# A change to a kernel

A Trainium2 kernel in raw Bass. Each change is traced through the code before it is run; then its result is given, and at the end why.

## The inputs

From the reference program:

~~~python
D_MODEL = 1024
BATCH = 1
SEQ = 128
DEPTH = 2
DEC_BATCH = 1
DEC_SEQ = 1024
PAST_LEN = 128
GRID_W = 64
HEAD_DIM = 64
ATT_HEADS = 8
ATT_KV_HEADS = 2
ATT_GROUP = ATT_HEADS // ATT_KV_HEADS
ATT_WIDTH = ATT_HEADS * HEAD_DIM
KV_WIDTH = ATT_KV_HEADS * HEAD_DIM
M_HEADS = 4
M_DIM = 64
M_WIDTH = M_HEADS * M_DIM
G_GROUPS = 4
G_WIDTH = D_MODEL - ATT_WIDTH - M_WIDTH
CHUNK = 128
Q_BLOCK = 128
D_FF = 4 * D_MODEL
ROPE_BASE = 10000.0
EPS = 1e-6
DEEPNORM_ALPHA = (2 * DEPTH) ** 0.25
DEEPNORM_BETA = (8 * DEPTH) ** -0.25
PROJ_SIZES = (ATT_WIDTH, KV_WIDTH, KV_WIDTH, M_WIDTH, M_WIDTH, M_WIDTH, M_WIDTH, 4 * M_HEADS, G_WIDTH, G_WIDTH)
PROJ_WIDTH = ATT_WIDTH + 2 * KV_WIDTH + 4 * M_WIDTH + 4 * M_HEADS + 2 * G_WIDTH
kernel_name = "hybrid_diffusion_prefix_step"
_drawn_inputs = setup_inputs
def setup_inputs(seed: int = 0) -> dict:
    key = jax.random.key(seed)
    ks = jax.random.split(key, 32)
    nrm = lambda k, shape, s: jax.random.normal(k, shape, jnp.float32) * s
    D = D_MODEL
    gate_off = jnp.array([0.0, 3.0, 0.0, 3.0], jnp.float32)[None, :, None]
    return {
        "x_prompt": nrm(ks[0], (BATCH, SEQ, D), 1.0),
        "x_sample": nrm(ks[1], (DEC_BATCH, DEC_SEQ, D), 1.0),
        "c": nrm(ks[2], (DEC_BATCH, D), 1.0),
        "cache_attn_k": nrm(ks[3], (DEC_BATCH, DEPTH, PAST_LEN, ATT_KV_HEADS, HEAD_DIM), 1.0),
        "cache_attn_v": nrm(ks[4], (DEC_BATCH, DEPTH, PAST_LEN, ATT_KV_HEADS, HEAD_DIM), 1.0),
        "state_mlstm_C": nrm(ks[5], (DEC_BATCH, DEPTH, 2, M_HEADS, M_DIM, M_DIM), 0.1),
        "state_mlstm_n": nrm(ks[6], (DEC_BATCH, DEPTH, 2, M_HEADS, M_DIM), 0.1),
        "state_mlstm_m": nrm(ks[7], (DEC_BATCH, DEPTH, 2, M_HEADS), 0.5),
        "c_ctx": nrm(ks[8], (D,), 1.0),
        "w_mod": nrm(ks[9], (DEPTH, D, 6 * D), 0.5 * D ** -0.5),
        "b_mod": nrm(ks[10], (DEPTH, 6 * D), 0.1),
        "w_in": nrm(ks[11], (DEPTH, D, PROJ_WIDTH), D ** -0.5),
        "q_norm_g": 1.0 + nrm(ks[12], (DEPTH, HEAD_DIM), 0.1),
        "k_norm_g": 1.0 + nrm(ks[13], (DEPTH, HEAD_DIM), 0.1),
        "mlstm_gate_b": gate_off + nrm(ks[14], (DEPTH, 4, M_HEADS), 0.3),
        "gmlp_ln_g": 1.0 + nrm(ks[15], (DEPTH, G_WIDTH), 0.1),
        "gmlp_ln_b": nrm(ks[16], (DEPTH, G_WIDTH), 0.02),
        "gmlp_ws": nrm(ks[17], (DEPTH, G_GROUPS, CHUNK, CHUNK), CHUNK ** -0.5),
        "gmlp_bs": 1.0 + nrm(ks[18], (DEPTH, G_GROUPS, CHUNK), 0.1),
        "w_out": nrm(ks[19], (DEPTH, D, D), DEEPNORM_BETA * D ** -0.5),
        "ln1_g": 1.0 + nrm(ks[20], (DEPTH, D), 0.1),
        "ln1_b": nrm(ks[21], (DEPTH, D), 0.02),
        "w_ff1": nrm(ks[22], (DEPTH, D, D_FF), D ** -0.5),
        "w_ff2": nrm(ks[23], (DEPTH, D_FF, D), DEEPNORM_BETA * D_FF ** -0.5),
        "ln2_g": 1.0 + nrm(ks[24], (DEPTH, D), 0.1),
        "ln2_b": nrm(ks[25], (DEPTH, D), 0.02),
    }
def setup_inputs(seed=0):
    import zlib
    import numpy as np
    out = dict(_drawn_inputs(seed))
    spreads = {}
    factors = {'cache_attn_k': 8.0,
     'cache_attn_v': 8.0,
     'state_mlstm_C': 8.0,
     'state_mlstm_n': 8.0,
     'state_mlstm_m': 8.0,
     'q_norm_g': 8.0,
     'gmlp_ln_g': 3.964,
     'gmlp_ln_b': 8.0,
     'gmlp_bs': 4.636}
    for name, (base, spread) in spreads.items():
        noise = np.random.default_rng([zlib.crc32(name.encode()), seed]).standard_normal(out[name].shape)
        drawn = base * np.exp(spread * noise) if base else spread * noise
        out[name] = jnp.asarray(drawn.astype(out[name].dtype))
    for name, factor in factors.items():
        out[name] = (out[name] * factor).astype(out[name].dtype)
    return out
~~~

## The kernel

This version passes the check below. Parts that the changes do not touch are left out, as marked.

~~~python
from contextlib import ExitStack
import numpy as np
import concourse.bass as bass
from concourse import mybir
ALU = mybir.AluOpType
ACT = mybir.ActivationFunctionType
AX = mybir.AxisListType
F32 = mybir.dt.float32
F32R = mybir.dt.float32r
P = 128
D = 1024
KT = D // P
SEQ = 128
DEC_SEQ = 1024
NS = DEC_SEQ // P
NT = NS + 1
TOK = NT * P
GRP = 3 * P
NL = 2
# ... lines 20 to 23 left out
FF = 4 * D
HC = 4 * P
NFF = FF // HC
W = 512
# ... lines 28 to 35 left out
G_IN, G_OUT, G_FF = 5, 2, 2 * NFF
GROUPS = G_IN + G_OUT + G_FF
RAW = 4
ROWS = 36
VE = HD + 1
PV = 2 * VE
# ... lines 42 to 50 left out
NSLOT = 11
NCH = 4
# ... lines 53 to 58 stand in the diff
        return [("w", n * SLOTS + j) for j in range(SLOTS)]
    out, m = [], NCH
    def chunks(n):
        nonlocal m
        n = min(n, CHUNKS - m)
        m += n
        return [("m", c * KT + k) for c in range(m - n, m) for k in range(KT)]
    for l in range(NL):
        for g in range(GROUPS):
# ... lines 68 to 75 stand in the diff
C_ID, C_MF, C_MB, C_BM, C_SEL, C_SELP = 0, 128, 256, 384, 514, 514 + 8
NCONST = C_SELP + 4 * 128
# ... lines 78 to 106 left out
def rope_tables():
# ... lines 108 to 110 left out
    out = np.zeros((DEC_SEQ, 2, HD), np.float32)
    for i, p in enumerate((pos // 64, pos % 64)):
        ang = (p.astype(np.float32)[:, None] * inv[None]).astype(np.float32)
        c, s = np.cos(ang), np.sin(ang)
        o = i * HD // 2
# ... lines 116 to 126 stand in the diff
        a_z = a_b + NT * ZW * 4
        a_a = a_z + NT * D * 4
        a_m = a_a + 2 * KT * TOK * 4
        a_end = 229344
        def region(start, end):
            free = [start]
            def place(name, shape, dt=F32, rows=P):
                t = nc.alloc_sbuf_tensor_at(name, [rows, *shape], dt, offset=free[0])
                free[0] += (int(np.prod(shape)) * 4 + 31) // 32 * 32
                assert free[0] <= end, (name, free[0] - end)
                return t
            return place
        put = region(a_w, a_b)
        w_hi = put("w_hi", [SLOTS, W], F32R)
        w_lo = put("w_lo", [SLOTS, W], F32R)
        w_raw = put("w_raw", [RAW, W])
        put = region(a_b, a_a)
# ... lines 144 to 146 left out
        put = region(a_a + KT * TOK * 4, a_m)
        modw += [put(f"modw{n}", [KT, W]) for n in range(2, NCH)]
        put = region(a_b, a_z)
        z = put("z", [NT, ZW])
        put = region(a_z, a_a)
        zq = put("zq", [NT, W])
        put = region(a_b, a_a)
        xr = put("xr", [NT * ZW + 256])
        put = region(a_b, a_a)
        xrr = put("xrr", [NT * ZW], F32R)
        put = region(a_z + 2 * D * 4, a_z + NT * W * 4)
        hf2 = put("hf2", [2, D])
        put = region(a_m + 6 * 512, a_m + 6 * 512 + 2 * TOK * 4)
# ... lines 160 to 165 stand in the diff
        sqr = put("sqr", [D])
        f_hi, f_lo, f_sq = [None] * 3, [None] * 3, [None] * 3
        put = region(a_z + NT * W * 4, a_a)
        f_hi[0], f_lo[0] = put("f_hi0", [TOK], F32R), put("f_lo0", [TOK], F32R)
        gate2 = put("gate2", [2, D])
        lcol2 = put("lcol2", [2, KT])
        put = region(a_z, a_z + NT * W * 4)
# ... lines 173 to 176 left out
        put = region(a_a, a_m)
        hi_f, lo_f = put("hi_f", [KT, TOK]), put("lo_f", [KT, TOK])
        put = region(a_a, a_m)
        put = region(a_a, a_m)
        hi = put("hi", [KT, TOK], F32R)
        lo = put("lo", [KT, TOK], F32R)
        put = region(a_z, a_a)
# ... lines 184 to 187 left out
        put = region(a_z, a_a)
# ... lines 189 to 208 left out
        put = region(a_hn, a_hn + 2080)
        selp = put("selp", [4, P])
        put = region(a_hn, a_hn + 4128)
        ktmp = put("ktmp", [5, HKV, HD])
        put = region(a_wt2, a_wt2 + 2 * MH * P * 4)
        kw = put("kw", [2, 256])
        kw2 = put("kw2", [2, 256])
        put = region(a_a, a_m)
# ... lines 217 to 225 left out
        put = region(a_a + 58368, a_m)
        kst2 = put("kst2", [HKV, 10 * P], F32R)
        qn = put("qn", [HQ * HD])
        put = region(a_m, a_end)
        ident = put("ident", [P])
# ... lines 231 to 235 left out
        modc = put("modc", [64])
        modr = put("modr", [P])
        modb = put("modb", [P])
        sc = put("sc", [KT, 2])
# ... lines 240 to 252 left out
        put = region(a_m + 4 * 512, a_m + 6 * 512)
        one_r = put("one_r", [P], F32R)
        ones = put("ones", [P])
        put = region(a_m + 6 * 512, a_m + 6 * 512 + 2 * TOK * 4)
# ... lines 257 to 262 left out
        put = region(a_m + 6 * 512, a_m + 6 * 512 + 2 * TOK * 4)
        qd = put("qd", [HQ, 2, HD])
        put = region(a_m + 6 * 512 + TOK * 4 + 2176, a_m + 6 * 512 + 2 * TOK * 4)
        kvt = put("kvt", [2, P])
        gq = put("gq", [2, HD])
        put = region(a_m + 6 * 512, a_m + 6 * 512 + 2 * TOK * 4)
        modb0 = put("modb0", [NCH, P])
# ... lines 270 to 275 stand in the diff
        names = """passed const_ld mk_done mod_b_ld mod_b0_ld mod_st mod_ready silu_e mod_ps mod_row mod_tp mod_col phase_end
            w_hi_done w_lo_done w_used
            xT_ps hf_done hi_done h_done row_ld
            z_ps z_done g_ps
            gr_done act_row dve_row abs_row kv_in kv_rs q_in q_rs rt_ps row_free ml_ld cs_ld ml_zero cs_ready
            u_v u_kw u_ps u_done m_st m_tp m_qk m_D m_S m_w m_sw m_num m_og m_fin st_out
            sp_out0 sp_out1 kva_ld kvb_ld zq_ld zq_rest gm_ld gm_vn gm_ps gm_done k_ones
            at_ld v_st kd_done kd_ps k_hi k_lo kv_out
# ... lines 284 to 290 stand in the diff
        mod_w_ld = [sem(f"mod_w_ld{j}") for j in range(NCH)]
        y_st = [sem(f"y_st{j}") for j in range(3)]
# ... lines 293 to 299 stand in the diff
        def x_halves(n):
# ... lines 301 to 325 left out
        def own(eng):
            eng.sem_inc(S["passed"], 1)
# ... lines 328 to 338 left out
        def walk(eng, L, step, between=None):
# ... lines 340 to 348 left out
            if between is not None:
                between(range(RAW, SLOTS))
# ... lines 351 to 353 left out
            return L * (GROUPS * SLOTS) + g * SLOTS + j
# ... lines 355 to 365 stand in the diff
            for j in js:
                act.wait_ge(w_ld[j % RAW], landed("w", slot(L, g, j)))
# ... lines 368 to 371 left out
                act.copy(w_hi[:, j, :], w_raw[:, j % RAW, :]).then_inc(S["w_hi_done"], 1)
        def split_lo(dve, L, g, js=range(SLOTS)):
            for j in js:
                dve.wait_ge(S["w_hi_done"], slot(L, g, j) + 1)
                dve.tensor_tensor(w_lo[:, j, :], w_raw[:, j % RAW, :], w_hi[:, j, :].bitcast(F32),
                                  ALU.subtract).then_inc(S["w_lo_done"], 1)
# ... lines 378 to 386 left out
        def _(sp):
            sp.dma_start(ident[:], consts[:, C_ID:C_ID + P]).then_inc(S["const_ld"], 16)
            sp.dma_start(maskt[:].rearrange("p a b -> p (a b)"), consts[:, C_MF:C_MF + 2 * P]).then_inc(S["const_ld"], 16)
            sp.dma_start(condt[:], cond).then_inc(S["const_ld"], 16)
            def mod_chunk(n):
                sp.dma_start(modw[n][:], w_mod[n]).then_inc(mod_w_ld[n], 16)
            for n in range(NCH - 1):
                mod_chunk(n)
            def x_rows(j):
                sp.dma_start(acc[:, 3 * j:3 * j + 3], x_in[3 * j:3 * j + 3].rearrange("t p d -> p t d")).then_inc(x_ld[j], 16)
            for i, (kind, n) in enumerate(RING):
# ... lines 398 to 400 left out
                if i == SLOTS:
                    x_rows(1)
# ... lines 403 to 409 stand in the diff
        def _(pool):
            pool.memset(half[:], -0.5)
            pool.sem_inc(S["h_done"], START)
            pool.sem_inc(S["sum_done"], START)
# ... lines 414 to 419 stand in the diff
                pool.dma_start(modb[:], b_mod[m]).then_inc(S["mod_b_ld"], 16)
            def gates_out(m):
                l, c = m // (3 * NCH), m % NCH
# ... lines 423 to 430 stand in the diff
                r = rs[:, t:t + 1]
                pool.wait_ge(S["ln_sq"], n + 1)
                pool.tensor_scalar(r, r, 1.0 / D, EPS, ALU.mult, ALU.add)
                pool.drain()
                ins = pool.tensor_tensor(r, r, half[:, 0:1], ALU.pow)
                if first:
                    pool.drain()
                    ins = pool.tensor_tensor(nbias[:, t:t + 1], r, nmean[:, t:t + 1], ALU.mult)
                ins.then_inc(S["ln_rstd"], 1)
            for L in range(NL):
                pool.dma_start(rcon[:], row_in[L]).then_inc(S["row_ld"], 16)
                if not L:
                    pool.wait_ge(S["mod_ps"], NCH * KT)
# ... lines 444 to 471 left out
                def states_out(d, h):
                    part = slice((h % 2) * HD, (h % 2) * HD + HD)
# ... lines 474 to 532 left out
                def residual_in():
# ... lines 534 to 536 left out
                    pool.dma_start(x_halves(0), (y_out if L else x_in).rearrange("t p d -> p t d")[:, :, 0:W]).then_inc(S["xa_ld"], 16)
                    pool.wait_ge(S["mod_st"], stored(L))
# ... lines 539 to 545 stand in the diff
                    pool.tensor_tensor(dg[:, n_, h], ident[:], nm[:, n_, h:h + 1].broadcast_to([P, P]),
                                       ALU.mult).then_inc(S["dg_done"], 1)
                def step(t, g, nk, pk, nn, prep):
                    G, E, B, A = counts(L, t, g)
                    def added(k):
                        pool.wait_ge(S["ex_done"], START + E + k + 1)
                        pool.wait_ge(S["sum_done"], START + A + k - 1) if k > 1 else pool.wait_ge(S["pv_done"], START + B - PASSES)
                        pool.tensor_tensor(psm[:, g], psm[:, g] if k > 1 else pr[:, 0], pr[:, k], ALU.add).then_inc(S["sum_done"], 1)
# ... lines 554 to 567 left out
                pool.dma_start(x_halves(1), xin[:, :, W:D]).then_inc(S["xb_ld"], 16)
                for k in range(2):
                    pool.dma_start(lnb[:, k], ln_gb[L, k].partition_broadcast(P)).then_inc(S["xb_ld"], 16)
                for t in range(NT):
                    deviation(2 * NT * L + t, t, True)
                own(pool)
                pool.dma_start(lcol2[:], ln_cols[L][:, 2:4]).then_inc(S["lc2_ld"], 16)
# ... lines 575 to 586 stand in the diff
                def store2(t):
                    pool.wait_ge(S["y_rdy"], NT * L + t + 1)
                    own(pool)
# ... lines 590 to 597 left out
            for j in range(3):
                pool.wait_ge(y_st[j], 16 * 3 * NL)
        @block.scalar
        def _(act):
# ... lines 602 to 655 left out
            def weights(L, n, d):
# ... lines 657 to 665 left out
                for h in range(MH):
                    ins = act.activation(wts[n % 2][:, d, h], ps[:, 3, h * P:(h + 1) * P], ACT.Exp,
                                         bias=cols[:, n, 0, d, h:h + 1])
                ins.then_inc(S["m_w"], 1)
            for L in range(NL):
# ... lines 671 to 745 left out
                def values_in():
# ... lines 747 to 750 left out
                    for v in range(HKV):
# ... lines 752 to 754 left out
                        ins = act.copy(vst[:, v, 9, 0:HD], z[:, 0, 3 * P + c:3 * P + c + HD])
# ... lines 756 to 801 left out
                for t in range(NT):
                    act.wait_ge(S["yT_ps"], NT * L + t + 1)
                    for k in range(2):
                        ins = act.copy(hi[:, 4 * k:4 * k + 4, t * P:(t + 1) * P],
# ... lines 806 to 823 left out
                def hidden(i, b):
                    n = 12 * (NFF * L + i) + b
                    g = b % 3
                    act.wait_ge(S["h_ps"], START + n + 1)
                    f = hidden_sq(b // 3, 3 * g, 3 * g + 3)
                    act.activation(f, ps[:, g, 0:GRP].rearrange("p (a b) -> p a b", b=P), ACT.Relu).then_inc(S["r_done"], 1)
                    act.drain()
                    act.activation(hidden_hi(b // 3, 3 * g, 3 * g + 3), f, ACT.Square).then_inc(S["fhi_done"], 1)
                def chunk(i):
# ... lines 833 to 837 left out
                    split_hi(act, L, 2 * i + 8, (S["h_ps"], START + 12 * (NFF * L + i) + 12), range(RAW, SLOTS))
                    hidden(i, 11)
# ... lines 840 to 845 stand in the diff
                    squares(n, t, x_row(t).rearrange("p a (b c) -> p a b c", c=P),
                            hi_f[:, :, t * P:(t + 1) * P].rearrange("p (a b) c -> p a b c", b=4))
                if L < NL - 1:
# ... lines 849 to 864 left out
        def _(dve):
# ... lines 866 to 874 left out
            dve.tensor_tensor(sc[:], sce[:], condt[:], ALU.mult).then_inc(S["mod_ready"], 1)
            def mod_rows(m, bank):
                dve.wait_ge(S["mod_ps"], KT * (m + 1))
                if m < NCH:
                    dve.wait_ge(S["mod_b0_ld"], 16)
                else:
                    dve.wait_ge(S["mod_b_ld"], 16 * (m - NCH + 1))
                if m:
                    before = [n for n in range(m) if kind_of(n) < 2]
                    dve.wait_ge(S["mod_tp"], len(before))
                    if kind_of(m - 1) == 2:
                        dve.wait_ge(S["mod_st"], 64 * (m - len(before)))
                own(dve)
                b = modb0[:, m] if m < NCH else modb
                for j in range(4):
# ... lines 890 to 901 stand in the diff
                        ins = dve.tensor_scalar(modc[:, o:o + 5:4], src, 1.0, None, ALU.add)
                ins.then_inc(S["mod_col"], 1)
# ... lines 904 to 908 left out
            def modulate1(L, t):
# ... lines 910 to 912 left out
                for kt in range(KT // 2):
                    ins = dve.tensor_scalar(hf[:, u, kt * P:(kt + 1) * P], ps[:, T_BANKS[t % 2][0], kt * P:(kt + 1) * P],
                                            col(L, 0, 1, kt, int(t < NS)), col(L, 0, 0, kt, int(t < NS)), ALU.mult, ALU.add)
                ins.then_inc(S["hf_done"], 1)
# ... lines 917 to 921 left out
            def b2(ap, n):
                return ap.unsqueeze(len(ap.shape)).broadcast_to([*ap.shape, n])
            def negated_mean(t, a, b):
                dve.drain()
                dve.tensor_scalar(nmean[:, t:t + 1], a, b, -1.0 / D, ALU.add, ALU.mult).then_inc(S["ln_mu"], 1)
            def normal(n, t, x, weights, done):
# ... lines 928 to 930 left out
                dve.wait_ge(S["ln_rstd"], n + 1)
                dve.scalar_tensor_tensor(x, x, rs[:, t:t + 1], w_row(weights, 1), ALU.mult, ALU.add).then_inc(done, 1)
            def modulate2(L, t):
# ... lines 934 to 936 left out
                for kt in range(KT // 2):
                    ins = dve.tensor_scalar(hf2[:, u, kt * P:(kt + 1) * P], ps[:, X_BANKS[u][0], kt * P:(kt + 1) * P],
                                            mixed(1, kt, int(t < NS)), mixed(0, kt, int(t < NS)), ALU.mult, ALU.add)
                ins.then_inc(S["hf_done"], 1)
            for L in range(NL):
                dve.drain()
                for t in range(NT) if not L else ():
                    modulate1(L, t)
                    if t:
# ... lines 946 to 960 stand in the diff
                dve.memset(r_r[:], 1.0)
# ... lines 962 to 1009 left out
                for a in range(3):
                    src = ps[:, 4 + a, 0:12 * ROWS].rearrange("p (b q r) -> p b q r", b=3, r=ROWS)
                    for d in range(2):
                        dve.tensor_copy(cols[:, 3 * a:3 * a + 3, :, d], src[:, :, :, 32 * d:32 * d + MH])
                for p_ in range(2):
                    dve.tensor_copy(dec[:, :, 0, p_], ps[:, 7, p_ * NT:p_ * NT + NS])
                    ins = dve.tensor_copy(dec[:, :, 1, p_], ps[:, 7, (2 + p_) * NT:(2 + p_) * NT + NS][:, ::-1])
# ... lines 1017 to 1019 left out
                def keys_w(n):
# ... lines 1021 to 1023 left out
                    for d in range(2):
                        ins = dve.scalar_tensor_tensor(kws[n % 2][:, d].rearrange("p (h e) -> p h e", e=HD),
# ... lines 1026 to 1028 left out
                def states(n, s_f, s_b):
                    dve.wait_ge(S["u_ps"], START + NT * L + n + 1)
                    for d, s_ in enumerate((s_f, s_b)):
                        for e in range(2):
                            a = slice(HD * e, HD * e + HD)
                            src = ps[a, 4 + 2 * (n % 2) + d, 0:2 * PV].rearrange("p (a b) -> p a b", b=PV)
                            ins = dve.tensor_copy(cs[a, s_, d], src[:, :, e * VE:(e + 1) * VE])
# ... lines 1036 to 1282 left out
                def y_low(t):
                    dve.wait_ge(S["y_hi"], NT * L + t + 1)
                    for k in range(2):
                        r = (slice(None), slice(4 * k, 4 * k + 4), slice(t * P, (t + 1) * P))
                        ins = dve.tensor_tensor(lo[r], ps[:, X_BANKS[t % 2][k], :].rearrange("p (a b) -> p a b", b=P),
                                                hi[r].bitcast(F32), ALU.subtract)
                    ins.then_inc(S["y_lo"], 1)
                def residual(n, t):
# ... lines 1291 to 1296 left out
                    dve.scalar_tensor_tensor(r, r, ALPHA, lnt[:, (n + t) % 2], ALU.mult, ALU.add,
                                             accum_out=mv[:, t, n:n + 1]).then_inc(S["xr_half"], 1)
                def mixed_columns(w, done, at):
# ... lines 1300 to 1306 left out
                    for g in range(2):
                        shift = modc[:, at:at + 16].rearrange("p (a b) -> p a b", b=8)[:, :, g * 4:g * 4 + 4]
                        ins = dve.tensor_tensor(q(mcol[:, 0, g]), q(mcol[:, 0, g]), shift, ALU.add)
# ... lines 1310 to 1343 left out
                def hidden(i, b):
# ... lines 1345 to 1347 left out
                    dve.wait_ge(S["fhi_done"], n + 1)
                    dve.tensor_tensor(f, f, f, ALU.mult)
                    dve.drain()
                    dve.tensor_tensor(l, f, h.bitcast(F32), ALU.subtract).then_inc(S["flo_done"], 1)
                def summed(i, s_, by_halves):
                    n = 18 * (NFF * L + i) + s_
                    t, h_ = output_blocks(by_halves)[s_]
                    dve.wait_ge(S["f_ps"], START + n + 1)
                    if not i and not s_:
                        dve.wait_ge(S["g2_ld"], 64 * (L + 1))
# ... lines 1358 to 1360 left out
                    if i < NFF - 1:
# ... lines 1362 to 1380 stand in the diff
                for i in range(NFF - 1):
# ... lines 1382 to 1389 stand in the diff
                    split_lo(dve, L, 2 * i + 9, range(RAW, SLOTS))
                    summed(i, 17, True)
                    dve.drain()
                chunk(NFF - 1)
                def modulate_next(t):
                    n, u = 2 * NT * (L + 1) + t, t % 2
                    dve.wait_ge(S["xT_ps"], n + 1)
                    for kt in range(KT // 2):
                        ins = dve.tensor_scalar(lo_row(t)[:, kt], ps[:, N_BANKS[u][0], kt * P:(kt + 1) * P],
                                                mixed(1, kt, int(t < NS)), mixed(0, kt, int(t < NS)), ALU.mult, ALU.add)
                    ins.then_inc(S["hf_done"], 1)
# ... lines 1401 to 1408 left out
                    dve.tensor_tensor(x_row(t), x_row(t), w_row(lnb2, 1), ALU.add).then_inc(S["y_rdy"], 1)
# ... lines 1410 to 1441 left out
        def _(pe):
# ... lines 1443 to 1448 left out
            def mod_slots(m, ks, bank):
                c = m % NCH
                if m and ks[0] == 0:
                    pe.wait_ge(S["mod_row"], m)
                for k in ks:
                    if m < NCH:
                        src = modw[m][:, k]
                        pe.wait_ge(mod_w_ld[m], 16)
                    else:
                        n = m * KT + k
                        src = w_raw[:, AT["m", n] % RAW]
                        pe.wait_ge(w_ld[AT["m", n] % RAW], landed("m", n))
                    for j in range(4):
# ... lines 1462 to 1473 stand in the diff
            def product(out, a_hi, a_lo, b_hi, b_lo, first, last, used=None):
# ... lines 1475 to 1479 left out
            def dense(L, g, t, bank, cols_, wait_w, last_tile, done):
                out = ps[:, bank, 0:cols_]
                a = slice(t * P, (t + 1) * P)
                for k in range(KT):
                    if wait_w:
                        pe.wait_ge(S["w_lo_done"], slot(L, g, k) + 1)
# ... lines 1486 to 1488 left out
            for L in range(NL):
                def first_turned(t):
                    if t % 3 == 0:
                        pe.wait_ge(x_ld[t // 3], 16)
                    if t == 1:
                        pe.wait_ge(S["mod_col"], NCH)
                    if t > 1:
                        pe.wait_ge(S["hi_done"], t - 1)
                    for k in range(KT):
                        mm = pe.transpose(ps[:, T_BANKS[t % 2][k // 4], (k % 4) * P:(k % 4 + 1) * P], acc[:, t, k * P:(k + 1) * P], ident[:])
# ... lines 1499 to 1504 stand in the diff
                            pe.wait_ge(S["w_lo_done"], slot(L, 0, k) + 1)
                        mm = product(ps[:, G_BANKS[L][g], 0:GRP], w_hi[:, k, 256:384], w_lo[:, k, 256:384], hi[:, k, a], lo[:, k, a],
# ... lines 1507 to 1511 left out
                else:
                    pe.wait_ge(S["f_acc"], START + 18 * NFF * L)
# ... lines 1514 to 1525 stand in the diff
                        return
                    n, w_ = (2, 4) if len(here) == 3 else (3, 3)
                    i, at = (t - 1) // n, (t - 1) % n * w_
                    if i < len(here):
                        mod_slots(NCH + here[i], range(at, min(at + w_, KT)), 3)
                    if 0 < i <= len(here) and at == 0 and kind_of(NCH + here[i - 1]) < 2:
                        mod_turn(NCH + here[i - 1], 2)
# ... lines 1533 to 1593 left out
                for c in range(G_IN):
                    for t in range(NT):
                        x = 9 * c + t
                        s_ = x - 27
                        bank = x % 2 if s_ < 0 else 1 if s_ < NT or not t else t % 2
                        if not (L or c):
                            if t == NT - 1:
# ... lines 1601 to 1608 stand in the diff
                            pe.wait_ge(S["gm_done"], NT * (L + 1))
                        dense(L, c, t, bank, W if c else 256, (c or not L) and t == 0, t == NT - 1, S["z_ps"])
# ... lines 1611 to 1620 stand in the diff
                        if c == 2 and t:
                            states(t - 1)
# ... lines 1623 to 1634 left out
                def keys_T(n):
                    src = keys_of(n) if n < NS else kvt[:, 0] if n == NS else keys_of(NS)
# ... lines 1637 to 1787 left out
                for t in range(NT):
                    pe.wait_ge(S["xr_half"], START + 18 * L + 9 + t - 2)
# ... lines 1790 to 1801 stand in the diff
                        if not i and not m and not ks[0]:
# ... lines 1803 to 1807 left out
                        if ks[0] == 0:
                            pe.wait_ge(S["r_done"], START + n - 2)
                        for k in ks:
                            if b == 0:
                                pe.wait_ge(S["w_lo_done"], slot(L, 2 * i + 7, k) + 1)
                            freed = b == 11 and k not in (0, KT // 2) or b == 9 and k == KT // 2
                            mm = product(ps[:, g, 0:GRP], w_hi[:, k, m * P:(m + 1) * P], w_lo[:, k, m * P:(m + 1) * P],
                                         hi[:, k, a], lo[:, k, a], k == 0, k == KT - 1, S["w_used"] if freed else None)
# ... lines 1816 to 1822 stand in the diff
                        n = 18 * (NFF * L + i) + s_
                        if s_ in (0, 6, 12):
                            pe.wait_ge(S["flo_done"], START + 12 * (NFF * L + i) + 10 + s_ // 6)
                        pe.wait_ge(S["f_acc"], START + n - 2)
                        for m in range(4):
                            if t == 0:
                                pe.wait_ge(S["w_lo_done"], slot(L, 2 * i + 8, 4 * hf_ + m) + 1)
# ... lines 1830 to 1832 left out
                                freed = t == NT - 1 and (m or hf_)
# ... lines 1834 to 1840 stand in the diff
                    pe.wait_ge(S["xn_done"], 2 * NT * L + NT + t + 1)
                    pe.wait_ge(S["r_done"], START + 12 * NFF * (L + 1))
                    pe.wait_ge(S["hi_done"], 2 * NT * (L + 1) + t - 1)
# ... lines 1844 to 1856 stand in the diff
           c_ctx, w_mod, b_mod, w_in, q_norm_g, k_norm_g, mlstm_gate_b, gmlp_ln_g, gmlp_ln_b, gmlp_ws, gmlp_bs,
           w_out, ln1_g, ln1_b, w_ff1, w_ff2, ln2_g, ln2_b):
    f = np.float32
    a = {k: np.asarray(v) for k, v in locals().items() if k != "f"}
    out = {}
    out["x_in"] = np.concatenate([a["x_sample"].reshape(NS, P, D), a["x_prompt"].reshape(1, P, D)])
    out["cond"] = np.stack([a["c_ctx"].reshape(KT, P), a["c"].reshape(KT, P)], -1).transpose(1, 0, 2)
# ... lines 1864 to 1874 stand in the diff
    first[:, :, 0:256] = ug
    for kind, at in ((0, 256), (2, 256 + 32), (1, 256 + 64), (3, 256 + 96)):
        first[:, :, at:at + MH] = gm[:, :, kind * MH:(kind + 1) * MH]
    slots = np.zeros((NL * GROUPS * SLOTS, P, W), f)
# ... lines 1879 to 1931 left out
~~~

## The check

Each version is built for the chip and then run in the instruction-level simulator with its race detector on. The run must end, and the outputs must be finite and agree with the reference within bounds. A version can fail by a data race, a semaphore race, a deadlock, NaN or inf, wrong values, a read of memory that it has not written, or a refusal by the build. The simulator fills memory that was never written with NaN and refuses most reads of bytes that still belong to an earlier tile.

## Change 1, to the kernel above

~~~diff
--- before.py
+++ after.py
@@ -53,6 +53,8 @@
 CHUNKS = NL * 3 * NCH
 HALVES = ((0, 1, 2, 3), (6, 7, 8, 9), (4, 5, 10, 11))
 Z_CHUNKS = {0: (0, 1, 2), 1: (3, 4), 2: (5, 6, 7)}
+M_ROWS = 3 * NCH
+TURNED_CHUNKS = range(G_IN + G_OUT + 2, G_IN + G_OUT + 2 + 3 * NCH, 2)
 FF_CHUNKS = 2
 def ring_order():
     def group(n):
@@ -68,8 +70,8 @@
             out += group(l * GROUPS + g)
             if l == 0 and g in Z_CHUNKS:
                 out += chunks(len(Z_CHUNKS[g]))
-            if l == 0 and g >= G_IN + G_OUT:
-                out += chunks(1)
+            if l == 0 and g in TURNED_CHUNKS:
+                out += chunks(2)
     return out
 RING = ring_order()
 AT = {e: i for i, e in enumerate(RING)}
@@ -116,11 +118,12 @@
         out[:, 0, o:o + n], out[:, 0, o + n:o + 2 * n] = c, c
         out[:, 1, o:o + n], out[:, 1, o + n:o + 2 * n] = -s, s
     return out.reshape(NS, P, 2, HD).transpose(1, 0, 2, 3)
-def build(nc, x_in, cond, w_mod, m_slots, b_mod, w_slots, consts, rope, cache_k, cache_v, state0, row_in,
+def build(nc, x_in, cond, w_mod, m_slots, b_mod, b_cols, w_slots, consts, rope, cache_k, cache_v, state0, row_in,
           qk_g, gln, ws_t, bs_t, ln_gb, ln_cols, y_out, k_out, v_out, c_out, n_out, m_out):
     zq_dram = nc.dram_tensor("zq_dram", (NT, P, W), F32, kind="Internal").ap()
     zk_dram = nc.dram_tensor("zk_dram", (NT, P, 2 * P), F32, kind="Internal").ap()
-    gate_dram = nc.dram_tensor("gate_dram", (NL, 2, 2, D), F32, kind="Internal").ap()
+    sc_dram = nc.dram_tensor("sc_dram", (D * 2,), F32, kind="Internal").ap()
+    gate_dram = nc.dram_tensor("gate_dram", (NL, 2, 2, 2, W), F32, kind="Internal").ap()
     with ExitStack() as ctx:
         a_w = 16512
         a_b = a_w + (2 * SLOTS + RAW) * W * 4
@@ -160,6 +163,8 @@
         lnb = put("lnb", [2, D])
         put = region(a_m + 6 * 512, a_m + 6 * 512 + 2 * TOK * 4)
         lnb2 = put("lnb2", [2, D])
+        put = region(a_m + 6 * 512, a_m + 6 * 512 + 2 * TOK * 4)
+        scb = put("scb", [D, 2])
         put = region(a_z + NT * W * 4, a_a)
         gate = put("gate", [2, D])
         lnt = put("lnt", [2, W])
@@ -270,6 +275,10 @@
         a_bias = a_m + 6 * 512 + 2 * TOK * 4 + 64 * 4 + P * 4
         put = region(a_bias, a_bias + P * 4)
         ss = put("ss", [NT, 11])
+        put = region(a_bias - P * 4, a_bias)
+        bcol = put("bcol", [CHUNKS - M_ROWS, 4])
+        put = region(a_bias + P * 4 + 2 * KT * 4, a_bias + P * 4 + 6 * KT * 4)
+        gcol = put("gcol", [4, 2, NCH])
         ps = ctx.enter_context(nc.psum_tensor("ps", [P, 8, 512], F32))
         def sem(name):
             return ctx.enter_context(nc.semaphore(name))
@@ -284,7 +293,7 @@
             qd_done q_ps q_hi_done q_lo_done s_ps mx_done dg_done st_ps ex_done sum_done pv_done mb_ps mb_done
             o_cp sm_cp ot_ps oy_done
             yT_ps y_hi y_lo o_out xr_half xa_ld xb_ld ln_ld xn_done xr_done lc_ld mc_done
-            h_ps r_done fhi_done flo_done f_ps f_acc ln_mu ln_sq ln_rstd y_rdy g2_ld lc2_ld""".split()
+            sc_st scb_ld bcol_ld mod_used mod_gate gate_tp gate_rows h_ps r_done fhi_done flo_done f_ps f_acc ln_mu ln_sq ln_rstd y_rdy g2_ld lc2_ld""".split()
         S = dict((n, sem(n)) for n in names)
         w_ld = [sem(f"w_ld{j}") for j in range(RAW)]
         x_ld = [sem(f"x_ld{j}") for j in range(3)]
@@ -293,7 +302,7 @@
         X_BANKS = ((3, 4), (5, 7))
         N_BANKS = ((0, 1), (2, 6))
         T_BANKS = ((4, 5), (6, 7))
-        G_BANKS = ((2, 3, 6), (4, 5, 6))
+        G_BANKS = ((2, 2, 2), (4, 5, 6))
         def x_half(t, n):
             o = t * ZW + n * (ZW - W)
             return xr[:, o:o + W]
@@ -355,11 +364,11 @@
         def landed(kind, n):
             return 16 * (AT[kind, n] // RAW + 1)
         def ff_chunks(l, i):
-            if l:
+            if l or not i:
                 return []
-            return [m for m in range(3 * NCH + FF_CHUNKS * i, 3 * NCH + FF_CHUNKS * (i + 1)) if m < CHUNKS]
+            return [m for m in range(M_ROWS + FF_CHUNKS * (i - 1), M_ROWS + FF_CHUNKS * i) if m < CHUNKS]
         def stored(l):
-            return 16 * 4 * NCH * (l + 1)
+            return 16 * 4 * NCH + 16 * l
         def kind_of(m):
             return m // NCH % 3
         def split_hi(act, L, g, prev, js=range(SLOTS)):
@@ -403,7 +412,12 @@
                     x_rows(2)
                 if i >= RAW:
                     before, k = RING[i - RAW]
-                    sp.wait_ge(S["w_lo_done" if before == "w" else "mod_ps"], k + 1)
+                    if before == "w":
+                        sp.wait_ge(S["w_lo_done"], k + 1)
+                    elif k < M_ROWS * KT:
+                        sp.wait_ge(S["mod_ps"], k + 1)
+                    else:
+                        sp.wait_ge(S["mod_used"], (k - M_ROWS * KT) // 2 + 1)
                 src = w_slots[n] if kind == "w" else m_slots[n - NCH * KT]
                 sp.dma_start(w_raw[:, i % RAW, :], src).then_inc(w_ld[i % RAW], 16)
         @block.gpsimd
@@ -414,6 +428,9 @@
             pool.dma_start(modb0[:], b_mod[0:NCH].rearrange("c p f -> p c f")).then_inc(S["mod_b0_ld"], 16)
             pool.wait_ge(S["mk_done"], 1)
             pool.memset(ones[:], 1.0)
+            pool.wait_ge(S["mod_ready"], 1)
+            own(pool)
+            pool.dma_start(sc_dram.rearrange("(p k) -> p k", p=P), sc[:].rearrange("p k c -> p (k c)")).then_inc(S["sc_st"], 16)
             def bias_of(m):
                 if m > NCH:
                     pool.wait_ge(S["mod_row"], m)
@@ -423,8 +440,8 @@
                 pool.wait_ge(S["mod_row"], m + 1)
                 own(pool)
                 for j in range(4):
-                    o = (j % 2) * W + c * P
-                    pool.dma_start(gate_dram[l, j // 2, :, o:o + P], modr[32 * j:32 * j + 2, :]).then_inc(S["mod_st"], 16)
+                    o = c * P
+                    pool.dma_start(gate_dram[l, j // 2, j % 2, :, o:o + P], modr[32 * j:32 * j + 2, :]).then_inc(S["mod_st"], 16)
             def power(ap):
                 return pool.tensor_tensor(ap, ap, half[:, 0:ap.shape[1]], ALU.pow)
             def deviation(n, t, first):
@@ -539,7 +556,7 @@
                     for g in range(2):
                         for n in range(2):
                             pool.dma_start(gate[:, g, n * W:(n + 1) * W],
-                                           gate_dram[L, 0, g, n * W:(n + 1) * W].partition_broadcast(P)).then_inc(S["xa_ld"], 16)
+                                           gate_dram[L, 0, n, g].partition_broadcast(P)).then_inc(S["xa_ld"], 16)
                 def diagonal(G, g, h):
                     pool.wait_ge(S["mx_done"], START + HG * (G + 1) + h + 1)
                     n_ = 1 - g
@@ -575,12 +592,17 @@
                 for g in range(2):
                     for n in range(2):
                         pool.dma_start(gate2[:, g, n * W:(n + 1) * W],
-                                       gate_dram[L, 1, g, n * W:(n + 1) * W].partition_broadcast(P)).then_inc(S["g2_ld"], 16)
-                for m in range(3 * NCH, CHUNKS) if L == 0 else ():
-                    bias_of(m)
-                    if kind_of(m) == 2:
-                        gates_out(m)
+                                       gate_dram[L, 1, n, g].partition_broadcast(P)).then_inc(S["g2_ld"], 16)
                 pool.wait_ge(S["xr_done"], NT * (L + 1))
+                if L == 0:
+                    pool.wait_ge(S["sc_st"], 16)
+                    own(pool)
+                    pool.dma_start(bcol[:].rearrange("p a b -> p (a b)"), b_cols).then_inc(S["bcol_ld"], 16)
+                    pool.dma_start(scb[:].rearrange("p d c -> p (d c)"), sc_dram.partition_broadcast(P)).then_inc(S["scb_ld"], 16)
+                    pool.wait_ge(S["gate_rows"], 1)
+                    own(pool)
+                    pool.dma_start(gate_dram[1].rearrange("k n g (c p) -> (k n g c) p", p=P), modr[0:32, :]).then_inc(S["mod_st"], 16)
+                    pool.wait_ge(S["mod_used"], (CHUNKS - M_ROWS) * 4)
                 own(pool)
                 for k in range(2):
                     pool.dma_start(lnb2[:, k], ln_gb[L, 2 + k].partition_broadcast(P)).then_inc(S["ln_ld"], 16)
@@ -840,6 +862,11 @@
                 for i in range(NFF - 1):
                     chunk(i)
                     split_hi(act, L, 2 * i + 9, (S["f_ps"], START + 18 * (NFF * L + i) + 18))
+                if L < NL - 1:
+                    act.wait_ge(S["gate_tp"], 1)
+                    act.wait_ge(S["mod_st"], stored(0))
+                    own(act)
+                    act.copy(modr[0:32, :], ps[0:32, 6, 0:P]).then_inc(S["gate_rows"], 1)
                 chunk(NFF - 1)
                 def squares2(t):
                     n = 2 * NT * L + NT + t
@@ -890,12 +917,12 @@
                     r = slice(32 * j, 32 * j + 2)
                     ins = dve.tensor_tensor(modr[r, :], ps[r, bank, m % NCH * P:(m % NCH + 1) * P], b[r, :], ALU.add)
                 ins.then_inc(S["mod_row"], 1)
-            def mod_columns(m, bank):
+            def mod_columns(m, bank, at=0):
                 k, c = kind_of(m), m % NCH
                 dve.wait_ge(S["mod_tp"], len([n for n in range(m + 1) if kind_of(n) < 2]))
                 for j in range(4):
                     o = 32 * k + 8 * j + c
-                    src = ps[:, bank, 32 * j:32 * j + 2]
+                    src = ps[:, bank, at + 32 * j:at + 32 * j + 2]
                     if j < 2:
                         ins = dve.tensor_copy(modc[:, o:o + 5:4], src)
                     else:
@@ -946,15 +973,18 @@
                         low(2 * NT * L + t - 1, t - 1, hf[:, (t - 1) % 3])
                     else:
                         split_lo(dve, 0, 0, range(RAW, SLOTS))
+                    if t in (4, 6, 8):
+                        if t > 4:
+                            mod_columns(NCH + t // 2 - 3, 2, GRP)
+                        mod_rows(NCH + t // 2 - 2, 3)
                 if not L:
                     low(2 * NT * L + NS, NS, hf[:, NS % 3])
+                    mod_columns(NCH + 2, 2, GRP)
                 def modulation(c, part):
                     for i in Z_CHUNKS.get(c, ())[part:part + 1] if L == 0 else ():
                         mod_rows(NCH + i, 3)
                         if kind_of(NCH + i) < 2:
                             mod_columns(NCH + i, 2)
-                for part in range(3):
-                    modulation(0, part)
                 split_lo(dve, L, 1)
                 dve.wait_ge(S["gr_done"], 3 * L + 3)
                 dve.scalar_tensor_tensor(r_b[:], rf[:], -1.0, rf[:], ALU.mult, ALU.max).then_inc(S["abs_row"], 1)
@@ -1362,19 +1392,49 @@
                         dve.tensor_tensor(a, a, f, ALU.add).then_inc(S["f_acc"], 1)
                     else:
                         dve.scalar_tensor_tensor(a, a, 1.0, f, ALU.mult, ALU.add, accum_out=mv[:, t, h_:h_ + 1]).then_inc(S["f_acc"], 1)
-                def modulation(i, part):
-                    for m in ff_chunks(L, i)[part:part + 1]:
-                        mod_rows(m, 6)
-                        if kind_of(m) < 2:
-                            mod_columns(m, 7)
+                def mod_block(m, j):
+                    k, c, n = kind_of(m), m % NCH, m * KT + 2 * j
+                    s_ = AT["m", n] % RAW
+                    if (m, j) == (M_ROWS, 0):
+                        dve.wait_ge(S["scb_ld"], 16)
+                        dve.wait_ge(S["bcol_ld"], 16)
+                    for h in range(2):
+                        dve.wait_ge(w_ld[s_ + h], landed("m", n + h))
+                    raw = w_raw[:, s_:s_ + 2].rearrange("p a b -> p (a b)")
+                    for g in range(2):
+                        o = 32 * k + 8 * j + 4 * g + c
+                        dst = modc[:, o:o + 1] if k < 2 else gcol[:, j, g, c:c + 1]
+                        dve.drain()
+                        ins = dve.scalar_tensor_tensor(ps[:, 6:8].rearrange("p a b -> p (a b)"), raw, 1.0, scb[:, :, g],
+                                                       ALU.mult, ALU.mult, accum_out=dst)
+                    ins.then_inc(S["mod_used"], 1)
+                def mod_bias(m):
+                    k, c = kind_of(m), m % NCH
+                    dve.drain()
+                    if k < 2:
+                        mc = modc[:, 32 * k:32 * k + 32].rearrange("p (j g c) -> p j g c", j=4, g=2)[:, :, :, c]
+                    else:
+                        mc = gcol[:, :, :, c]
+                    ins = dve.tensor_tensor(mc, mc, b2(bcol[:, m - M_ROWS], 2), ALU.add)
+                    if k < 2:
+                        dve.drain()
+                        dve.tensor_scalar(mc[:, 2:4], mc[:, 2:4], 1.0, None, ALU.add)
+                        dve.drain()
+                    else:
+                        ins.then_inc(S["mod_gate"], 1)
+                def modulation(i, b):
+                    for m in ff_chunks(L, i)[b // 4:b // 4 + 1]:
+                        mod_block(m, b % 4)
+                        if b % 4 == 3:
+                            mod_bias(m)
                 def chunk(i):
                     for b in range(9):
                         hidden(i, b)
                         if not i:
                             weighted1(b)
+                        modulation(i, b)
                     split_lo(dve, L, 2 * i + 8, range(RAW))
                     hidden(i, 9)
-                    modulation(i, 0)
                     hidden(i, 10)
                     split_lo(dve, L, 2 * i + 8, range(RAW, SLOTS))
                     hidden(i, 11)
@@ -1382,8 +1442,6 @@
                     chunk(i)
                     for b in range(14):
                         summed(i, b, True)
-                        if b == 10:
-                            modulation(i, 1)
                     split_lo(dve, L, 2 * i + 9, range(RAW))
                     for b in range(14, 17):
                         summed(i, b, True)
@@ -1462,12 +1520,12 @@
                         mm = pe.matmul(ps[32 * j:32 * j + 2, bank, c * P:(c + 1) * P], sc[:, k, :], src[:, j * P:(j + 1) * P],
                                        start=(k == 0), stop=(k == KT - 1))
                     mm.then_inc(S["mod_ps"], 1)
-            def mod_turn(m, bank):
+            def mod_turn(m, bank, at=0):
                 pe.wait_ge(S["mod_row"], m + 1)
                 before = len([n for n in range(m) if kind_of(n) < 2])
                 if before:
                     pe.wait_ge(S["mod_col"], before)
-                pe.transpose(ps[:, bank, 0:98], modr[0:98, :], ident[0:98, 0:98]).then_inc(S["mod_tp"], 1)
+                pe.transpose(ps[:, bank, at:at + 98], modr[0:98, :], ident[0:98, 0:98]).then_inc(S["mod_tp"], 1)
             for m in range(NCH):
                 mod_slots(m, range(KT), 6)
                 mod_turn(m, 7)
@@ -1499,6 +1557,8 @@
                     mm.then_inc(S["xT_ps"], 1)
                 def gates(g):
                     pe.wait_ge(S["h_done"], START + 2 * NT * L + 3 * g + 3)
+                    if not L and g:
+                        pe.wait_ge(S["gr_done"], g)
                     a = slice(g * GRP, (g + 1) * GRP)
                     for k in range(KT):
                         if L and g == 0:
@@ -1514,12 +1574,11 @@
                     for g in range(3):
                         gates(g)
                 def first_modulation(t):
-                    m = Z_CHUNKS[0][t - 6] + NCH
-                    if t == 6:
-                        pe.wait_ge(S["gr_done"], 2)
-                    mod_slots(m, range(KT), 3)
-                    if t > 6:
-                        mod_turn(m - 1, 2)
+                    i, at = t // 2, t % 2 * 4
+                    if i < 3:
+                        mod_slots(NCH + i, range(at, at + 4), 3)
+                    if at and i:
+                        mod_turn(NCH + i - 1, 2, GRP)
                 def modulation(c, t):
                     here = Z_CHUNKS.get(c, ()) if L == 0 else ()
                     if not here or t == 0 or c == 0:
@@ -1601,8 +1660,6 @@
                                 gates(2)
                             if t + 2 < NT:
                                 first_turned(t + 2)
-                            elif t == NT - 1:
-                                first_modulation(t)
                             pe.wait_ge(S["h_done"], START + t + 1)
                         pe.wait_ge(S["z_done"], START + 45 * L + x - (1 if s_ < 1 or s_ > NT + 2 else 0))
                         if s_ == NT + 2:
@@ -1611,10 +1668,7 @@
                         if not (L or c):
                             if t in (2, 5):
                                 gates(t // 3)
-                            if 6 <= t < NT - 1:
-                                first_modulation(t)
-                            if t == NT - 1:
-                                mod_turn(NCH + Z_CHUNKS[0][2], 2)
+                            first_modulation(t)
                         modulation(c, t)
                         if c == 1 and t == 6:
                             rows_T()
@@ -1790,12 +1844,6 @@
                     dense(L, 6, t, t % 3, W, t == 0, t == NT - 1, S["o_out"])
                     if t >= 2:
                         x_turned(t - 2)
-                def modulation(i, part, k):
-                    for m in ff_chunks(L, i)[part:part + 1]:
-                        if k in range(KT):
-                            mod_slots(m, range(k, k + 1), 6)
-                        if k == KT + 1 and kind_of(m) < 2:
-                            mod_turn(m, 7)
                 def first_product(i):
                     for m, g, ks in hidden_blocks() if i else first_blocks():
                         b = 3 * m + g
@@ -1816,7 +1864,6 @@
                         if ks[-1] < KT - 1:
                             continue
                         mm.then_inc(S["h_ps"], 1)
-                        modulation(i, 0, b - 1)
                 def second_product(i, by_halves):
                     order = output_blocks(by_halves)
                     for s_, (t, hf_) in enumerate(order):
@@ -1834,7 +1881,6 @@
                             mm = product(ps[:, 3 + s_ % 3, :], hidden_hi(m, t, t + 1)[:, 0], hidden_lo(m, t, t + 1)[:, 0], w_hi[:, 4 * hf_ + m, :], w_lo[:, 4 * hf_ + m, :],
                                          m == 0, m == 3, S["w_used"] if freed else None)
                         mm.then_inc(S["f_ps"], 1)
-                        modulation(i, 1, s_ - 2)
                         if not by_halves and L < NL - 1 and t >= 2 and hf_:
                             next_turned(t - 2)
                 def next_turned(t):
@@ -1844,13 +1890,19 @@
                     for k in range(KT):
                         mm = pe.transpose(ps[:, N_BANKS[t % 2][k // 4], (k % 4) * P:(k % 4 + 1) * P], x_half(t, k // 4)[:, (k % 4) * P:(k % 4 + 1) * P], ident[:])
                     mm.then_inc(S["xT_ps"], 1)
+                def gates_turned():
+                    pe.wait_ge(S["mod_gate"], NCH)
+                    own(pe)
+                    pe.transpose(ps[0:32, 6, 0:P], gcol[:].rearrange("p j g c -> p (j g c)"), ident[:]).then_inc(S["gate_tp"], 1)
                 for i in range(NFF):
+                    if i == NFF - 1 and L < NL - 1:
+                        gates_turned()
                     first_product(i)
                     second_product(i, i < NFF - 1)
                 if L < NL - 1:
                     next_turned(7)
                     next_turned(8)
-_INS = ["x_in", "cond", "w_mod", "m_slots", "b_mod", "w_slots", "consts", "rope", "cache_k", "cache_v", "state0", "row_in",
+_INS = ["x_in", "cond", "w_mod", "m_slots", "b_mod", "b_cols", "w_slots", "consts", "rope", "cache_k", "cache_v", "state0", "row_in",
         "qk_g", "gln", "ws_t", "bs_t", "ln_gb", "ln_cols"]
 _OUTS = [(NT, P, D), (NL, P, P), (NL, P, P), (NL, 2, MH, HD, HD), (NL, 2, MH, HD, 1), (NL, 2, MH, 1)]
 def layout(x_prompt, x_sample, c, cache_attn_k, cache_attn_v, state_mlstm_C, state_mlstm_n, state_mlstm_m,
@@ -1864,11 +1916,15 @@
     wm = a["w_mod"].reshape(NL, KT, P, 12, NCH, P)[:, :, :, np.array(HALVES)].transpose(0, 3, 5, 1, 2, 4, 6)
     wm = wm.reshape(CHUNKS, KT, P, W)
     out["w_mod"] = wm[0:NCH].transpose(0, 2, 1, 3)
-    out["m_slots"] = wm[NCH:].reshape((CHUNKS - NCH) * KT, P, W)
+    by_rows = wm[NCH:M_ROWS].reshape((M_ROWS - NCH) * KT, P, W)
+    turned = wm[M_ROWS:].reshape(CHUNKS - M_ROWS, KT, P, 4, P).transpose(0, 3, 4, 2, 1)
+    turned = turned.reshape(CHUNKS - M_ROWS, 4, P, 2, W).transpose(0, 1, 3, 2, 4)
+    out["m_slots"] = np.concatenate([by_rows, turned.reshape((CHUNKS - M_ROWS) * KT, P, W)])
     bm = a["b_mod"].reshape(NL, 12, NCH, P)[:, np.array(HALVES)].transpose(0, 1, 3, 2, 4).reshape(CHUNKS, 4, P)
     b_rows = np.zeros((CHUNKS, 4, 32, P), f)
     b_rows[:, :, 0:2] = bm[:, :, None]
-    out["b_mod"] = b_rows.reshape(CHUNKS, P, P)
+    out["b_mod"] = b_rows.reshape(CHUNKS, P, P)[:M_ROWS]
+    out["b_cols"] = bm[M_ROWS:].reshape((CHUNKS - M_ROWS) * 4, P).T
     o = np.cumsum([0, 512, 128, 128, 256, 256, 256, 256, 16, 256, 256])
     qa, ka, va, qm, km, vm, om, gm, ug, vg = (a["w_in"][:, :, o[i]:o[i + 1]] for i in range(10))
     first = np.zeros((NL, D, W), f)
~~~

### Trace

1. The hunks in order.
- Constants: `M_ROWS` = 12, `TURNED_CHUNKS` = 9, 11, ..., 19. The ring places two chunks after each.
- `build` gains `b_cols` and `sc_dram`. `gate_dram` becomes (NL,2,2,2,W).
- New SBUF names: `scb`, `bcol`, `gcol`. New semaphores: `sc_st`, `scb_ld`, `bcol_ld`, `mod_used`, `mod_gate`, `gate_tp`, `gate_rows`.
- `G_BANKS[0]` goes from (2,3,6) to (2,2,2).
- `ff_chunks` and `stored` change; SP releases later m slots by `mod_used`.
- Pool stores `sc`, loads `bcol` and `scb`, stores layer 1 gates in one DMA, and delays `lnb2`.
- ACT copies bank 6 into `modr[0:32]`.
- DVE: `mod_columns` takes `at`. Chunks 4 to 6 move into the first tile loop; chunks 12 to 23 become `mod_block` over banks 6:8.
- PE: `mod_turn` takes `at`, `gates` waits on `gr_done`, `first_modulation` is respread, FF modulation is removed and `gates_turned` added.
- `layout`: `m_slots`, `b_mod` and `b_cols`.

2. Does the ring still feed every chunk? `ff_chunks(0,1)` = 12,13; `ff_chunks(0,6)` = 22,23; i=0 and i=7 give none. Ring groups 9 to 19 match 2i+7. Chunks start on multiples of 8 in the ring, so `s_` is 0 or 2 and `s_ + 1` stays below 4. Block (12,0) has n=96; SP's reuse wait is (96-96)//2+1 = 1, and slot 97 also gives 1. The last pair, 190 and 191, needs 48 = 12 × 4. `split_lo(2i+8)` follows all eight blocks, as the ring does, so the order holds.

3. Are the layouts equal? `sc_dram` holds p·16+k·2+c, so `scb` row d' is p·8+k. The host transposes to (m,j,f,p,k) and cuts 1024 into halves: slot m·8+2j+h. Both sides agree. The destination `32*k + 8*j + 4*g + c` matches the old `modc[:, o:o+5:4]`. `bcol` has 48 columns, index 4(m-12)+j, and +1 goes to j of 2 and 3 as before. `gcol` transposes to row 8j+4g+c, which is (k n g c) with j=2k+n, and the gate reads use `[L, 0, n, g]`. The values line up.

4. Space and lifetime. `scb` takes 8192 of 9216 bytes. Its load follows `xr_done` 9, the guard that `lnb2` already had over `lnb`. `lnb2` now waits for `mod_used` 48. `bcol` takes 192 of 512 bytes and `gcol` exactly 128. By the offsets `bcol` lies on `modr`: its load comes after `pool.wait_ge(S["mod_st"], stored(L))`, where 256 = 16 DMAs × 16. The ACT copy into `modr` waits for `gate_tp`, which follows `mod_gate` 4, after the last `bcol` read. What lies under `gcol` is left out of the print; the size fits two [KT,2] tensors.

5. Banks 6 and 7 in the FF. `hidden` uses 0 to 2 and the second product 3 to 5. `mod_block` writes fp32, which DVE may write to PSUM, and both its tensor inputs are in SBUF. PE returns to bank 6 through `pe.wait_ge(S["mod_gate"], NCH)`, then through `next_turned`, which waits for `r_done` START+96; ACT's copy precedes those relus. That area is ordered.

6. Can the layer end deadlock? ACT waits for `gate_tp` before chunk 7. PE transposes after `second_product(6)`, whose inputs ACT has already split. Pool's `gate_rows` wait holds only the layer 1 gate store, `lnb2` and later work. `stored(1)` = 272 = 256 + 16. No cycle shows.

7. First loop, semaphores by hand. PE t=1 finishes chunk 4 (`mod_ps` 40). DVE t=4 runs `mod_rows(4)` (`mod_row` 5). PE t=2 starts chunk 5, needing `mod_row` 5; DVE iteration 4 needs only `first_turned(4)`, issued earlier in that same step. PE t=3 runs `mod_turn(4, 2, GRP)` (`mod_tp` 5). DVE t=6 reads it, giving `mod_col` 5, which PE t=5 needs; `first_turned(6)` was issued at t=4. PE t=7 turns chunk 6; DVE reads it after `low(8)`. This closes, apart from the bias loads, whose Pool lines are left out.

8. Bank 2 in that loop. `gates` writes `ps[:, 2, 0:384]` and `mod_turn` writes columns 384 to 481 of the same bank, all quadrants. Do disjoint columns suffice? The Trainium skill's page "PSUM — Partial Sum Buffer" says they do not: a TensorE write and a VectorE or ScalarE access in one bank and quadrant collide whatever the columns, and must be ordered by bank. So each pair needs a wait.

9. Pair one: `mod_columns(6, 2, GRP)` on DVE against `gates(2)` on PE. DVE runs `low(2 * NT * L + NS, ...)`, which leads to `h_done` START+9, then reads bank 2, because `mod_tp` 7 was reached in PE step 7. PE at t=8 reaches `gates(2)` before `dense`, and waits for `h_done` START+9 and `gr_done` 2. The second wait covers the previous gate group's reader, not DVE's `mod_col` 7. The increment releasing PE comes just before the DVE reads, so the read and the first gate products start together.

10. Pair two: `mod_columns(4)` comes after `low(5)` in DVE iteration 6. `gates(1)` at PE t=5 waits for `h_done` START+6 and `gr_done` 1; `mod_col` 5 is waited for only later, in `mod_turn(5)`. `dense(5)` gives distance in time, but no semaphore orders them. The mirror case: `mod_turn(4)` at t=3 waits for `mod_row` and `mod_col`, with no direct `gr_done`, while the reader of gate group 0 may be in bank 2. That reader's code is left out, so this one stays open.

11. Did the earlier placement have this pair? The removed `if t == 6: pe.wait_ge(S["gr_done"], 2)` stood before the first use of banks 2 and 3 for modulation, and `gates(2)` used bank 6. The merge into one bank removes that separation. Accumulation is not hurt: each gate group runs uninterrupted on PE, and bank 3's chunk groups are kept apart by `mod_row`.

12. Weighing. Ring counts, layouts and FF scratch banks hold. The fault met first is the unordered sharing of bank 2 by PE's gate products and DVE's column reads in layer 0, clearest at t=8. The columns are disjoint, so numbers would survive if only bytes were compared; that is the main way to a pass. The forecast is a data race as a PSUM bank conflict.

Verdict before the run: it fails with a data race (chance of passing: 42 in 100).

### Result

The version failed with a data race.

~~~text
PsumBankConflict: PSUM bank conflict (core 0): PE WRITE(ps) and the earlier Activation READ(ps) both use PSUM bank 2, partitions 0-31, and nothing orders them: the earlier instruction is Activation instruction #46 and engine PE is only synchronized with Activation instructions through #33.
Prior Instruction I-2364 : ACT Activation wait:S[g_ps]>=1 out=[dt.float32@ri_125_set:[[1152, 36], [1, 384]]] in=[dt.float32@ps_set+1024:[[4096, 36], [1, 384]], dt.float32@rcon_133_set:[[3, 36], [1, 1]], 1, 0] func=ActivationFunctionType.Identity 
Current Instruction I-12511 :  PE Matmult wait:S[mod_col]>=4 out=[dt.float32@ps_set+1408:[[4096, 128], [1, 98]]] in=[dt.float32@ident_121_set:[[128, 98], [1, 98]], dt.float32@modr_128_set:[[128, 98], [1, 128]]] start_tensor_calc=True stop_tensor_calc=True is_transpose=True tile_size=(128, 128) tile_position=(0, 0)  update:S[mod_tp]++1
~~~

## Trying a fix

Step 10's mirror case is this: `mod_turn(4)` writes bank 2 with no `gr_done` wait while Activation #46 reads group 0, PE being synchronized through #33. `mod_turn` needs `gr_done`, and step 9's gate products need `mod_col`. Turning at t 4, 6, 7 likely lets ACT advance before each.

~~~diff
--- before.py
+++ after.py
@@ -1560,4 +1560,5 @@
                     if not L and g:
                         pe.wait_ge(S["gr_done"], g)
+                        pe.wait_ge(S["mod_col"], NCH + 2 * g - 1)
                     a = slice(g * GRP, (g + 1) * GRP)
                     for k in range(KT):
@@ -1576,8 +1577,9 @@
                 def first_modulation(t):
                     i, at = t // 2, t % 2 * 4
+                    if t in (4, 6, 7):
+                        pe.wait_ge(S["gr_done"], i - 1)
+                        mod_turn(NCH + (t - 3) // 2, 2, GRP)
                     if i < 3:
                         mod_slots(NCH + i, range(at, at + 4), 3)
-                    if at and i:
-                        mod_turn(NCH + i - 1, 2, GRP)
                 def modulation(c, t):
                     here = Z_CHUNKS.get(c, ()) if L == 0 else ()
~~~

The turns wait for `gr_done` 1, 2, 2; gate groups 1 and 2 wait for `mod_col` 5 and 7, so each bank 2 reader finishes before PE writes. Chunk 4 turns before chunk 6 starts, so `mod_row` 6 can arrive. The main risks are a deadlock through ACT's left-out order of gate reads, and a second fault hidden in the feed-forward part, where banks, semaphores or SBUF overlays were not reached. Chance of passing: 66 in 100.

The patched version passed the check.

The pass confirms the ordered version; it was not run on a chip. The patch cures the fault, keeps the shared bank 2 and gives up early turns for chunks 4 and 5, one tile later. The `mod_col` 5 wait is spare: chunk 6's `mod_row` 6 wait at t=4 already follows `mod_columns(4)`. No hunk was run alone, and the choice of steps guessed at ACT's left-out order. The lines that raise `gr_done` are left out too, so that it covers the Activation read is inferred from its waits and from the pass.

## Why change 1 failed

The deciding rule comes from the message and from the Trainium skill's page "PSUM — Partial Sum Buffer": accesses by two engines to one bank and quadrant must be ordered, whatever their columns. Before the change, `if t == 6: pe.wait_ge(S["gr_done"], 2)` held the modulation of chunks 4 to 6 off banks 2 and 3 until gate groups 0 and 1 were read. On a chip, overlap of the two raises `PSUM_COLLISION` and mostly corrupts the read; whether these instructions would overlap is not run.

The trace in hindsight. The forecast was right, but the cause it ranked first was another pair. Step 8 decided it, since disjoint columns do not help. The merge that step 11 names moved only groups 1 and 2 into bank 2; group 0, the one in the message, was there before.

Step 12 is false in "the fault met first is the unordered sharing of bank 2 by PE's gate products and DVE's column reads". The first is PE's transpose of chunk 4 at t=3 against the Activation read, which step 10 left open as its mirror case.

Step 10 is also false in "no semaphore orders them". At t=4 PE waits for `mod_row` 6 before chunk 6, and DVE raises it in `mod_rows(5)`, after `mod_columns(4)`. That covers `gates(1)` at t=5.

Step 9 rests on the unprinted body of `low`. Its pair at t=8 is likely real, but no run reported it; the patched version orders it by `mod_col` 7.

To carry over. When a change puts two users in one bank and quadrant of PSUM, list every engine that reads or writes there, and check that each pair of accesses by different engines is ordered, by a direct wait such as the removed `gr_done` one or through another semaphore, as `mod_row` 6 does for `gates(1)`.
